# A change to a kernel

A Trainium2 kernel in raw Bass. Each change is traced through the code before it is run; then its result is given, and at the end why.

## The inputs

From the reference program:

~~~python
D_MODEL = 1024
BATCH = 1
SEQ = 512
DEPTH = 2
GROUP_WIDTH = D_MODEL // 4
N_GROUP_HEADS = 4
HEAD_DIM = GROUP_WIDTH // N_GROUP_HEADS
SC_KERNEL = 3
CF_KERNEL = 31
FFN_KERNEL = 3
MOBA_BLOCK = 256
MOBA_TOPK = 3
QUERY_BLOCK = 128
ROPE_THETA = 500000.0
ROPE_DIM = HEAD_DIM // 4
MLA_Q_RANK = 3 * GROUP_WIDTH // 2
MLA_KV_RANK = GROUP_WIDTH // 2
MLA_NOPE_DIM = HEAD_DIM
MLA_ROPE_DIM = HEAD_DIM // 2
MLA_V_DIM = HEAD_DIM
D_FF = ((8 * D_MODEL // 3 + 127) // 128) * 128
EPS = 1e-6
NEG = -1e30
SC_COLS = 3 * GROUP_WIDTH
CF_COLS = 2 * GROUP_WIDTH
MOBA_COLS = 3 * GROUP_WIDTH
MLA_COLS = MLA_Q_RANK + MLA_KV_RANK + MLA_ROPE_DIM
IN_COLS = SC_COLS + CF_COLS + MOBA_COLS + MLA_COLS
SPLITS = (SC_COLS, SC_COLS + CF_COLS, SC_COLS + CF_COLS + MOBA_COLS)
MIX_WIDTH = 4 * GROUP_WIDTH
kernel_name = "hybrid_parallel_conv_moba_mla_block"
_drawn_inputs = setup_inputs
def setup_inputs(seed: int = 0) -> dict:
    key = jax.random.key(seed)
    ks = jax.random.split(key, 20)
    f32 = jnp.float32
    def nrm(k, shape, scale):
        return jax.random.normal(k, shape, f32) * scale
    def gain(k, shape):
        return 1.0 + 0.02 * jax.random.normal(k, shape, f32)
    L = DEPTH
    return {
        "x": jax.random.normal(ks[0], (BATCH, SEQ, D_MODEL), f32),
        "norm_mix_pre": gain(ks[1], (L, D_MODEL)),
        "norm_mix_post": gain(ks[2], (L, D_MODEL)),
        "norm_ffn_pre": gain(ks[3], (L, D_MODEL)),
        "norm_ffn_post": gain(ks[4], (L, D_MODEL)),
        "w_in": nrm(ks[5], (L, D_MODEL, IN_COLS), D_MODEL ** -0.5),
        "conv_a": nrm(ks[6], (L, SC_KERNEL, GROUP_WIDTH), SC_KERNEL ** -0.5),
        "conv_b": nrm(ks[7], (L, CF_KERNEL, GROUP_WIDTH), CF_KERNEL ** -0.5),
        "conv_b_bias": nrm(ks[8], (L, GROUP_WIDTH), 0.01),
        "ln_b_gain": gain(ks[9], (L, GROUP_WIDTH)),
        "ln_b_bias": nrm(ks[10], (L, GROUP_WIDTH), 0.01),
        "mla_q_norm": gain(ks[11], (L, MLA_Q_RANK)),
        "mla_kv_norm": gain(ks[12], (L, MLA_KV_RANK)),
        "w_uq": nrm(ks[13], (L, MLA_Q_RANK, N_GROUP_HEADS * (MLA_NOPE_DIM + MLA_ROPE_DIM)), MLA_Q_RANK ** -0.5),
        "w_ukv": nrm(ks[14], (L, MLA_KV_RANK, N_GROUP_HEADS * (MLA_NOPE_DIM + MLA_V_DIM)), MLA_KV_RANK ** -0.5),
        "w_out": nrm(ks[15], (L, MIX_WIDTH, D_MODEL), MIX_WIDTH ** -0.5),
        "w_ffn_up": nrm(ks[16], (L, D_MODEL, 2 * D_FF), D_MODEL ** -0.5),
        "conv_ffn": nrm(ks[17], (L, FFN_KERNEL, 2 * D_FF), FFN_KERNEL ** -0.5),
        "w_ffn_down": nrm(ks[18], (L, D_FF, D_MODEL), D_FF ** -0.5),
    }
def setup_inputs(seed=0):
    import zlib
    import numpy as np
    out = dict(_drawn_inputs(seed))
    spreads = {}
    factors = {'norm_ffn_post': 3.274,
     'conv_b_bias': 4.33,
     'ln_b_gain': 10.462,
     'ln_b_bias': 35.045,
     'mla_q_norm': 8.0,
     'mla_kv_norm': 8.0}
    for name, (base, spread) in spreads.items():
        noise = np.random.default_rng([zlib.crc32(name.encode()), seed]).standard_normal(out[name].shape)
        drawn = base * np.exp(spread * noise) if base else spread * noise
        out[name] = __import__('jax').numpy.asarray(drawn.astype(out[name].dtype))
    for name, factor in factors.items():
        out[name] = (out[name] * factor).astype(out[name].dtype)
    return out
~~~

## The kernel

This version passes the check below. Parts that the changes do not touch are left out, as marked.

~~~python
import concourse.bass as bass
from concourse import mybir
from contextlib import ExitStack
P = 128
T = 512
TC = T // P
D = 1024
KD = D // P
HALF = D // 2
DEPTH = 2
GW = 256
HEADS = 4
DH = 64
MLA_ROPE = 32
MLA_QK = DH + MLA_ROPE
Q_RANK, KV_RANK = 384, 128
D_FF = 2816
NF = D_FF // P
EPS = 1e-6
MASKED = -1e30
MOBA_SCALE = DH ** -0.5
MLA_SCALE = MLA_QK ** -0.5
CF_TAPS, SC_TAPS, FFN_TAPS = 31, 3, 3
# ... lines 24 to 28 left out
SMALL = []
# ... lines 30 to 34 left out
NSMALL = _at
VC = {n: a for n, a, _ in SMALL}
VC["conv_ffn"] = NSMALL
NVEC = NSMALL + FFN_TAPS * 2 * NF
HALFROWS = NVEC // 2
W_IN_COLS = ([CF0 + GW, CF0, CF0 + GW + P, CF0 + P]
# ... lines 41 to 45 left out
U_VAL = 8
U_KR = 11
U_UKV, U_UR, U_UQ = 21, 22, 23
U_OUT = 24
U_UP = U_OUT + 2 * KD
U_DOWN = U_UP + 2 * NF
NU = U_DOWN + 2 * NF
RAW, SPLIT = 3, 4
LEAD = 3
assert NU % SPLIT == 0
G_CF, G_QK, G_V, G_CKV, G_KR, G_CQ, G_SC = 0, 4, 8, 10, 11, 12, 15
G_MK, G_MV, G_MR, G_MQ, G_PV = 21, 23, 25, 26, 28
G_UP = 36
NG = G_UP + 2 * NF
STAT, SCORE0, PT_BANKS = 4, 5, (2, 3)
RING = (0, 1, 2, 3, 5, 6)
CF_BANK = 7
LATENT_BANKS = (5, 3, 6, 7, 0, 1, 2)
PV_BANKS = (0, 1, 7)
UP_BANKS = (4, 5, 6, 7)
MIX, FFN = 0, 1
def bank_of(g):
    if g < G_MK:
        return RING[g % len(RING)]
    if g < G_PV:
        return LATENT_BANKS[g - G_MK]
    if g < G_UP:
        return PV_BANKS[(g - G_PV) % 3]
    return UP_BANKS[(g - G_UP) % 4]
def bank_user(g):
    if bank_of(g) == CF_BANK:
        return None
    return max(u for u in range(g) if bank_of(u) == bank_of(g))
def y_bank(stage, c):
    return (4 + 2 * c) % 8 if stage == MIX else 2 * c
EVENTS = ["ckv", "cq", "ln"]
SQUARES = dict(ckv=1, cq=3, ln=2)
WIDTH = dict(ckv=KV_RANK, cq=Q_RANK, ln=GW)
NEV = len(EVENTS)
NSQ = sum(SQUARES.values())
NADD = NSQ - NEV
def squares_before(ev):
    return sum(SQUARES[e] for e in EVENTS[:EVENTS.index(ev)])
def adds_before(ev):
    return sum(SQUARES[e] - 1 for e in EVENTS[:EVENTS.index(ev)])
RMS_ORDER = [("y", 0), ("y", 1), ("x", 0), ("x", 1), ("y", 2), ("y", 3), ("x", 2), ("x", 3)]
def rms_no(l, stage, what, c):
    if l < 0:
        return c
    if (l, stage) == (DEPTH - 1, FFN):
        return TC + l * 16 + 8 + c
    return TC + l * 16 + stage * 8 + RMS_ORDER.index((what, c))
CF_VECTOR = {3: 2, 4: 1, 5: 1, 6: 1, 7: 1, 8: 4, 9: 4, 10: 4, 11: 2, 12: 4, 13: 4, 14: 3}
CF_SCALAR = {3: 1, **{g: 3 for g in range(4, 14)}}
assert sum(CF_VECTOR.values()) == CF_TAPS and sum(CF_SCALAR.values()) == CF_TAPS
N_ATT = 2 * HEADS * TC
NPROB = 3
TRAIL = 3
VALUES_AFTER = (3, 5, 6)
ATT_TAIL = TRAIL + 5
def hybrid_trunk_kernel(nc, inp, rope_tables, out):
# ... lines 107 to 109 left out
    ALU = mybir.AluOpType
    ACT = mybir.ActivationFunctionType
    def fp(ap):
        return ap.bitcast(f32)
    with ExitStack() as ctx:
        def sem(name):
            return ctx.enter_context(nc.semaphore(name))
        at = [-(-nc.sbuf_base // 32) * 32]
        def place(name, shape, dt, offset=None, width=4):
            size = width
            for n in shape[1:]:
                size *= n
            if offset is None:
                offset = at[0]
                at[0] += -(-size // 32) * 32
            return nc.alloc_sbuf_tensor_at(name, shape, dt, offset=offset)
# ... lines 126 to 128 left out
        hid = place("hid", [P, NF, 2, T], f32r)
        SLOT = 2 * T * 4
# ... lines 131 to 137 left out
        vec_all = place("vec_all", [P, DEPTH, NVEC], f32)
        var = place("var", [P, TC], f32)
        rstd = place("rstd", [P, TC], f32)
        ln_var = place("ln_var", [P, TC], f32)
        ln_rstd = place("ln_rstd", [P, TC], f32)
        power = place("power", [P, TC], f32)
        ssq = place("ssq", [P, 16], f32)
        rms_v = place("rms_v", [P, 16], f32)
        rms_r = place("rms_r", [P, 16], f32)
        negmax = place("negmax", [P, N_ATT], f32)
        rowsum = place("rowsum", [P, N_ATT], f32)
        rowinv = place("rowinv", [P, N_ATT], f32)
        tmp_at = at[0]
# ... lines 151 to 157 left out
        th = place("th", [P, T], f32, tmp_at + 4096)
        yt = place("yt", [P, 2, HALF], f32, tmp_at)
        xs = place("xs", [P, 2, D], f32, tmp_at + 4096)
        junk = place("junk", [P, D], bf16, tmp_at + 12288, width=2)
        assert tmp_at + 14336 <= nc.sbuf_usable_end, (tmp_at + 14336, nc.sbuf_usable_end)
        Y_SLOT = dict(a=0, b=2, c=4, d=6)
        QM, KM, VM, VL, CQN, CKVN, PT = 8, 10, 12, 14, 16, 19, 16
        def slot(n):
            return slots_at + n * SLOT
        vm = hid[:, VM:VM + 2, :, :].rearrange("p a b t -> p (a b t)").rearrange("p (s c d) -> p s c d", s=2, c=TC)
        vl = hid[:, VL:VL + 2, :, :].rearrange("p a b t -> p (a b t)").rearrange("p (s c d) -> p s c d", s=2, c=TC)
        pt_early = hid[:, PT:PT + 2, :, :].rearrange("p a b t -> p (a b t)")\
            .rearrange("p (n s k t) -> p n s k t", n=2, s=2, k=2)
        pt_late = hid[:, PT + 2:PT + 6, :, :].rearrange("p a b t -> p (a b t)")\
            .rearrange("p (n s k t) -> p n s k t", n=2, s=2, k=4)
        def pt_of(h, c, s):
            tile = pt_early if c < 2 else pt_late
            return tile[:, h % 2, s, 0:c + 1, (c % 2) * P:(c % 2 + 1) * P]
        cf_u = place("cf_u", [P, 2, T + CF_TAPS - 1], f32, slot(VL))
        sc_w = place("sc_w", [P, T], f32, slot(VL) + 5120)
        rot = place("rot", [P, 2, T], f32, slot(Y_SLOT["d"]))
        shuf = place("shuf", [P, T], f32, slot(Y_SLOT["d"] + 1))
        cf_th = place("cf_th", [P, 2, T], f32, slot(Y_SLOT["c"]))
        kr = place("kr", [P, 2, T], f32r, slot(Y_SLOT["c"] + 1))
        ml_rot = place("ml_rot", [P, T], f32, slot(Y_SLOT["d"]))
        ml_shuf = place("ml_shuf", [P, T], f32, slot(Y_SLOT["d"]) + 4 * T)
        ln_sq = place("ln_sq", [P, 2, T], f32, slot(Y_SLOT["d"] + 1))
        ml_rope = place("ml_rope", [P, 2, T], f32r, slot(Y_SLOT["d"] + 1))
        cf_tmp = place("cf_tmp", [P, 2, T], f32, slot(CQN + 2))
        lat = place("lat", [P, 4, T], f32, slot(20))
        rows = place("rows", [P, DEPTH, 2, P], f32, slot(4))
        gains = [place("gain_mix", [P, 2, D], f32, slot(QM)), place("gain_ffn", [P, 2, D], f32, slot(0))]
        ml_q = [xn[:, h, :, :] for h in range(HEADS)]
        ml_k = [xn[:, HEADS + h, :, :] for h in range(HEADS)]
        ps = ctx.enter_context(nc.psum_tensor("ps", [P, 8, T], f32))
        EV_BANK = dict(ckv=STAT, cq=STAT, ln=CF_BANK)
        EV_SQ = dict(ckv=sq, cq=sq, ln=ln_sq)
        EV_VAR = dict(ckv=var, cq=var, ln=ln_var)
        EV_RSTD = dict(ckv=rstd, cq=rstd, ln=ln_rstd)
        x_in = [sem(f"x_in{c}") for c in range(TC)]
        rows_in = sem("rows_in")
        gain_in = sem("gain_in")
        rope_in = sem("rope_in")
        raw_in = [sem(f"raw_in{s}") for s in range(RAW)]
        ident_set = sem("ident_set")
        hi_done = sem("hi_done")
        lo_done = sem("lo_done")
        vt_done = sem("vt_done")
        vec_set = sem("vec_set")
        ssq_done = sem("ssq_done")
        rms_var = sem("rms_var")
        rms_rstd = sem("rms_rstd")
# ... lines 210 to 244 left out
        rot_hi = sem("rot_hi")
        qk_ready = sem("qk_ready")
# ... lines 247 to 254 left out
        kr_taken = sem("kr_taken")
        kr_done = sem("kr_done")
        kr_hi = sem("kr_hi")
        kr_lo = sem("kr_lo")
        kr_placed = sem("kr_placed")
        keys_moved = sem("keys_moved")
        queries_moved = sem("queries_moved")
        rope_ready = sem("rope_ready")
        rope_placed = sem("rope_placed")
        qn_hi = sem("qn_hi")
        qn_ready = sem("qn_ready")
        kn_hi = sem("kn_hi")
        kn_ready = sem("kn_ready")
        q_taken = sem("q_taken")
        score_done = sem("score_done")
# ... lines 270 to 308 left out
        def unit_shape(u):
            if u in (U_VAL, U_VAL + 1):
                return 4, 2 * P
            if u == U_KR:
                return KD, MLA_QK
            if u == U_UKV:
                return 1, 2 * GW
            if u in (U_UR, U_UQ):
                return 3, P if u == U_UR else GW
            return (KD, P) if u < U_OUT or U_UP <= u < U_DOWN else (1, D)
        ROWS = 2 * (KD - 1) + 2 * (NF - 1)
# ... lines 320 to 335 left out
        def weights(u):
            nk, n = unit_shape(u)
            return wsp[:, u % SPLIT, :, 0:nk * n].rearrange("p s (k n) -> p s k n", n=n)
        def split_hi(act, l, u):
            l, u = l + u // NU, u % NU
            if l == DEPTH:
                return
            nk, n = unit_shape(u)
            r, turn = (l * NU + u) % RAW, (l * NU + u) // RAW
            act.wait_ge(raw_in[r], 16 * (turn + 1))
            if l * NU + u >= SPLIT:
                s, count = released(*divmod(l * NU + u - SPLIT, NU))
                act.wait_ge(s, count)
            act.activation(wsp[:, u % SPLIT, 0, 0:nk * n], raw[:, r, 0:nk * n], ACT.Copy).then_inc(hi_done, 1)
        def split_lo(eng, l, u):
            l, u = l + u // NU, u % NU
            if l == DEPTH:
                return
            nk, n = unit_shape(u)
            eng.wait_ge(hi_done, l * NU + u + 1)
            eng.tensor_tensor(wsp[:, u % SPLIT, 1, 0:nk * n], raw[:, (l * NU + u) % RAW, 0:nk * n],
                              fp(wsp[:, u % SPLIT, 0, 0:nk * n]), ALU.subtract).then_inc(lo_done, 1)
        def col(l, name, c=0):
            a = VC[name] + c
            return vec_all[:, l, a:a + 1]
        def xn_at(c, q, s):
            return xn[:, 4 * q:4 * q + 4, s, c * P:(c + 1) * P]
        def xt_at(stage, c, q):
            return ps[:, y_bank(stage, c) + q, :].rearrange("p (k t) -> p k t", t=P)
        def norm_no(l, stage):
            return 2 * l + stage + 1
        block = ctx.enter_context(nc.Block())
        @block.sync
        def _(sp):
            x_v = inp["x"][0, :, :].rearrange("(c p) f -> p c f", p=P)
            def load_x(c):
                sp.dma_start(x[:, c, :], x_v[:, c, :]).then_inc(x_in[c], 16)
            def load(l, u):
                if l * NU + u >= RAW:
                    sp.wait_ge(lo_done, l * NU + u - RAW + 1)
                src, nk, n = weight_source(l, u)
                r = (l * NU + u) % RAW
                dst = raw[:, r, 0:nk * n].rearrange("p (k n) -> p k n", n=n)
                sp.dma_start(dst, src).then_inc(raw_in[r], 16)
            def load_gain(stage, i, name, l):
                sp.dma_start(gains[stage][:, i, :], inp[name][l, :].partition_broadcast(P)).then_inc(gain_in, 16)
            def place_heads(l):
                sp.wait_ge(group_done, l * NG + G_MK)
                sp.wait_ge(kr_lo, l + 1)
                for h in (1, 3):
                    sp.dma_start(fp(ml_k[h][DH:MLA_QK, :, :]), fp(kr[DH:MLA_QK, :, :])).then_inc(kr_placed, 16)
                sp.wait_ge(kn_ready, l * 2 + 2)
                for h in (1, 3):
                    sp.dma_start(fp(ml_k[h][0:DH, :, :]), fp(ml_k[h - 1][DH:P, :, :])).then_inc(keys_moved, 16)
                sp.wait_ge(qn_ready, l * 2 + 2)
                for h in (1, 3):
                    sp.dma_start(fp(ml_q[h][0:DH, :, :]), fp(ml_q[h - 1][DH:P, :, :])).then_inc(queries_moved, 16)
                sp.wait_ge(keys_moved, (l + 1) * 32)
                for h in (0, 2):
                    sp.dma_start(fp(ml_k[h][DH:MLA_QK, :, :]), fp(kr[DH:MLA_QK, :, :])).then_inc(kr_placed, 16)
                sp.wait_ge(rope_ready, l + 1)
                sp.wait_ge(queries_moved, (l + 1) * 32)
                for h in range(HEADS):
                    r0 = MLA_ROPE * h
                    sp.dma_start(fp(ml_q[h][DH:MLA_QK, :, :]), fp(ml_rope[r0:r0 + MLA_ROPE, :, :])).then_inc(rope_placed, 16)
            load_x(0)
            load_x(1)
            load(0, 0)
            load_x(2)
            load(0, 1)
            load_x(3)
            load(0, 2)
            for table, tile in zip(rope_tables, (rope_c, rope_d)):
                sp.dma_start(tile[:, :, :], table.rearrange("s p t -> p s t")).then_inc(rope_in, 16)
            for l in range(DEPTH):
                for u in range(NU):
# ... lines 412 to 416 left out
                    if u == U_OUT + 4:
                        sp.wait_ge(score_done, l * N_ATT + N_ATT // 2)
                        load_gain(MIX, 0, "norm_mix_post", l)
                        load_gain(MIX, 1, "norm_ffn_pre", l)
                    if u == U_DOWN + NF + 5:
                        sp.wait_ge(row_done, l * ROWS + 2 * (KD - 1) + NF - 1 + 2)
                        load_gain(FFN, 0, "norm_ffn_post", l)
                        if l + 1 < DEPTH:
# ... lines 425 to 431 left out
        def _(pe):
            def product(dst, a, b, start, stop):
                pe.matmul(dst, a[0], b[0], start=start, stop=False, skip_group_check=True)
                pe.matmul(dst, a[0], b[1], start=False, stop=False, skip_group_check=True)
                return pe.matmul(dst, a[1], b[0], start=False, stop=stop, skip_group_check=True)
            def pair(tile, rows_=slice(0, P)):
                return tile[rows_, 0, :], tile[rows_, 1, :]
            def weights_ready(l, u):
                pe.wait_ge(lo_done, l * NU + u + 1)
            def dense(u, bank, rhs, m=P, c0=0, cols=slice(0, T), ks=None):
                w = weights(u)
                nk = len(rhs)
                for k in ks or range(nk):
                    last = product(ps[0:m, bank, cols], (w[:, 0, k, c0:c0 + m], w[:, 1, k, c0:c0 + m]), rhs[k],
                                   k == 0, k == nk - 1)
                return last
# ... lines 448 to 477 left out
            def bank_taken_over(l, g):
                user = bank_user(g)
                if user is not None:
                    bank_free(l, user)
            def transposes_x(n, stage, c):
                pe.wait_ge(xs_done, n * TC + c + 1)
                for q in range(2):
                    for i in range(4):
                        k = 4 * q + i
                        last = pe.transpose(xt_at(stage, c, q)[:, i, :], xs[:, c % 2, k * P:(k + 1) * P], ident[:, :])
                    last.then_inc(xt_done, 1)
# ... lines 489 to 528 left out
            def spread(ev, l):
                pe.wait_ge(rstd_done, l * NEV + EVENTS.index(ev) + 1)
                for c in range(TC):
                    last = pe.matmul(ps[:, EV_BANK[ev], c * P:(c + 1) * P], EV_RSTD[ev][:, c:c + 1].to_broadcast([P, P]),
                                     ident[:, :], start=True, stop=True)
                last.then_inc(spread_done, 1)
# ... lines 535 to 543 left out
            for l in range(DEPTH):
# ... lines 545 to 608 left out
                def scores(t):
                    h, c = divmod(t, TC)
                    if t < 2:
                        bank_free(l, (G_MK, G_MV)[t])
                    else:
                        pe.wait_ge(masked, l * N_ATT + t - 1)
                    if h < HEADS:
                        r0 = DH * (h % 2)
                        q, k = hid[:, QM + h // 2], hid[:, KM + h // 2]
                        r = slice(r0, r0 + DH)
                    else:
                        if c == 0:
                            if t == N_ATT // 2:
                                pe.wait_ge(keys_moved, (l + 1) * 32)
                                pe.wait_ge(queries_moved, (l + 1) * 32)
                                pe.wait_ge(kr_placed, (l + 1) * 64)
                                pe.wait_ge(rope_placed, (l + 1) * 64)
                        q, k = ml_q[h - HEADS], ml_k[h - HEADS]
                        r = slice(0, MLA_QK)
                    n = (c + 1) * P
                    product(ps[:, SCORE0 + t % 2, 0:n], (q[r, 0, c * P:n], q[r, 1, c * P:n]),
                            (k[r, 0, 0:n], k[r, 1, 0:n]), True, True).then_inc(score_done, 1)
                def transposes(t):
                    c = t % TC
                    pe.wait_ge(prob_done, l * N_ATT + t + 1)
                    if t >= 2:
                        pe.wait_ge(pt_ready, l * N_ATT + t - 1)
                    else:
                        bank_free(l, (G_MQ + 1, G_MK + 1)[t])
                    for kc in range(c + 1):
                        last = pe.transpose(ps[:, PT_BANKS[t % 2], kc * P:(kc + 1) * P],
                                            prob[:, t % NPROB, kc * P:(kc + 1) * P], ident[:, :])
                    last.then_inc(pt_done, 1)
# ... lines 642 to 659 left out
                def keep_clock():
                    pe.matmul(ps[:, STAT, :], hid[:, QM, 0, 0:P], hid[:, KM, 0, :], start=True, stop=True,
                              skip_group_check=True)
# ... lines 663 to 701 left out
        def _(pool):
            pool.memset(ident[:, :], 0.0).then_inc(ident_set, 1)
            pool.memset(causal[:, :], 0.0).then_inc(ident_set, 1)
            pool.memset(ones[:, :], 1.0).then_inc(ident_set, 1)
            pool.wait_ge(ident_set, 3)
            pool.affine_select(out=ident[:, :], in_=ident[:, :], compare_op=ALU.not_equal, fill=1.0, base=0,
                               pattern=[[-1, P]], channel_multiplier=1).then_inc(ident_set, 1)
            pool.affine_select(out=causal[:, T - P:T], in_=causal[:, T - P:T], compare_op=ALU.is_ge, fill=MASKED,
                               base=0, pattern=[[-1, P]], channel_multiplier=1).then_inc(ident_set, 1)
            pool.memset(power[:, :], -0.5).then_inc(ident_set, 1)
            pool.wait_ge(ident_set, 6)
            def sums(ev, l):
                for k in range(1, SQUARES[ev]):
                    pool.wait_ge(sq_done, l * NSQ + squares_before(ev) + k + 1)
                    if k > 1:
                        pool.wait_ge(add_done, l * NADD + adds_before(ev) + k - 1)
                    tile = EV_SQ[ev]
                    pool.tensor_tensor(tile[:, 0, :], tile[:, 0, :], tile[:, 1, :], ALU.add).then_inc(add_done, 1)
            def rsqrt(ev, l):
                pool.wait_ge(var_done, l * NEV + EVENTS.index(ev) + 1)
                pool.tensor_tensor(EV_RSTD[ev][:, :], EV_VAR[ev][:, :], power[:, :], ALU.pow).then_inc(rstd_done, 1)
            def token_rsqrt(n):
                i = n % 16
                pool.wait_ge(rms_var, n + 1)
                pool.tensor_tensor(rms_r[:, i:i + 1], rms_v[:, i:i + 1], power[:, 0:1], ALU.pow).then_inc(rms_rstd, 1)
            for c in range(TC):
                token_rsqrt(rms_no(-1, FFN, "x", c))
            for l in range(DEPTH):
                for j in range(1, CF_TAPS):
                    pool.wait_ge(cf_prod, l * CF_TAPS + j + 1)
                    if j > 1:
                        pool.wait_ge(cf_sum, l * (CF_TAPS - 1) + j - 1)
                    pool.tensor_tensor(cf_out[:, 1, :], cf_out[:, 1, :], cf_tmp[:, j % 2, :], ALU.add)\
                        .then_inc(cf_sum, 1)
# ... lines 736 to 763 left out
        def _(dve):
            class Steps:
                n = 0
                def mark(self, ins):
                    ins.then_inc(v_step, 1)
                    self.n += 1
                def wait(self):
                    dve.wait_ge(v_step, self.n)
            st = Steps()
            def own(s, count):
                dve.wait_ge(s, count)
            def group_ready(g, l):
                dve.wait_ge(group_done, l * NG + g + 1)
            def token_var(n):
                i = n % 16
                dve.wait_ge(ssq_done, n + 1)
                dve.tensor_scalar(rms_v[:, i:i + 1], ssq[:, i:i + 1], 1.0 / D, EPS, ALU.mult, ALU.add)\
                   .then_inc(rms_var, 1)
            def token_scale(n):
                dve.wait_ge(rms_rstd, n + 1)
                return rms_r[:, n % 16:n % 16 + 1]
            def update(l, stage, c):
                n = l * 2 * TC + stage * TC + c
                r = token_scale(rms_no(l, stage, "y", c))
                b = y_bank(stage, c)
                if n:
                    own(x_done, n)
                dve.scalar_tensor_tensor(yt[:, :, :], ps[:, b:b + 2, :], r,
                                         gains[stage][:, 0, :].rearrange("p (b f) -> p b f", f=HALF),
                                         ALU.mult, ALU.mult).then_inc(yt_done, 1)
                own(yt_done, n + 1)
                dve.tensor_tensor(x[:, c, :], x[:, c, :], yt[:, :, :].rearrange("p b f -> p (b f)"), ALU.add)\
                   .then_inc(x_done, 1)
            def normed(l, stage, c):
                n = norm_no(l, stage)
                r = token_scale(rms_no(l, stage, "x", c))
                if n * TC + c >= 2:
                    dve.wait_ge(xt_done, (n * TC + c - 2) * 2 + 2)
                dve.scalar_tensor_tensor(xs[:, c % 2, :], x[:, c, :], r, gains[stage][:, 1, :], ALU.mult, ALU.mult)\
                   .then_inc(xs_done, 1)
            def normed_lo(l, stage, c):
                n = norm_no(l, stage)
                for q in range(2):
                    dve.wait_ge(xh_done, (n * TC + c) * 2 + q + 1)
                    dve.tensor_tensor(xn_at(c, q, 1), xt_at(stage, c, q), fp(xn_at(c, q, 0)), ALU.subtract)\
                       .then_inc(xl_done, 1)
            def vectors(l):
                dve.wait_ge(vt_done, l + 1)
                st.mark(dve.tensor_copy(vec_all[:, l, :], ps[:, 5 + l, 0:NVEC]))
                st.wait()
                a = VC["conv_b"]
                dve.tensor_scalar(vec_all[:, l, a:a + 2 * CF_TAPS], ps[:, 5 + l, a:a + 2 * CF_TAPS], 0.5, None,
                                  ALU.mult).then_inc(vec_set, 1)
            def start(c):
                return rms_no(-1, FFN, "x", c)
# ... lines 819 to 837 left out
            def event_var(ev, l):
                dve.wait_ge(stat_done, l * NEV + EVENTS.index(ev) + 1)
                dve.tensor_scalar(EV_VAR[ev][:, :], ps[:, EV_BANK[ev], 0:TC], 1.0 / WIDTH[ev], EPS, ALU.mult, ALU.add)\
                   .then_inc(var_done, 1)
            def scale_ready(ev, l):
                dve.wait_ge(spread_done, l * NEV + EVENTS.index(ev) + 1)
            for l in range(DEPTH):
                own(vec_set, l + 1)
                dve.memset(cf_u[:, :, 0:CF_TAPS - 1], 0.0)
                st.mark(dve.memset(sc_u[:, 0:SC_TAPS - 1], 0.0))
                def rotate(e, shuf_, table, half, rows_, g, taken, count):
                    mask = [(j + half) % (2 * half) if j < 2 * half else j for j in range(32)]
                    src = ps[rows_, bank_of(g), :]
                    dve.tensor_tensor(e, src, table[rows_, 0, :], ALU.mult)
                    dve.stream_shuffle(shuf_, src, mask).then_inc(taken, 1)
                    own(taken, count)
                    st.mark(dve.tensor_tensor(shuf_, shuf_, table[rows_, 1, :], ALU.mult))
                    st.wait()
                    return dve.tensor_tensor(e, e, shuf_, ALU.add)
                def rot_lo(n):
                    dve.wait_ge(rot_hi, l * 5 + n + 1)
                    dst, e = hid[:, (QM, KM, QM + 1, KM + 1)[n]], rot[:, n % 2, :]
                    dve.tensor_tensor(dst[:, 1, :], e, fp(dst[:, 0, :]), ALU.subtract).then_inc(qk_ready, 1)
                def group_a_lo(c):
                    dve.wait_ge(y_hi, l * 4 + 3 * c + 1)
                    dst = hid[:, Y_SLOT["a"] + c]
                    dve.tensor_tensor(dst[:, 1, :], sc_w[:, :], fp(dst[:, 0, :]), ALU.subtract).then_inc(y_ready, 1)
                cf_j = 0
                for g in range(G_MK):
# ... lines 867 to 870 left out
                    if G_V < g <= G_V + 2:
                        i = g - 1 - G_V
                        dve.wait_ge(vm_hi, l * 2 + i + 1)
                        dve.tensor_tensor(vm[:, 1, 2 * i:2 * i + 2, :],
                                          ps[:, bank_of(g - 1), :].rearrange("p (c d) -> p c d", c=2),
                                          fp(vm[:, 0, 2 * i:2 * i + 2, :]), ALU.subtract).then_inc(vm_ready, 1)
                    if g == G_KR + 2:
                        dve.wait_ge(kr_hi, l + 1)
                        dve.tensor_tensor(kr[DH:MLA_QK, 1, :], rot[DH:MLA_QK, 0, :], fp(kr[DH:MLA_QK, 0, :]),
                                          ALU.subtract).then_inc(kr_lo, 1)
                    if g in (14, 18):
                        event_var("ckv" if g == 14 else "cq", l)
                    if g == 17:
                        scale_ready("ckv", l)
                        dve.tensor_tensor(lat[:, 3, :], lat[:, 3, :], ps[:, STAT, :], ALU.mult).then_inc(lat_norm, 1)
                    if g == 18:
                        dve.wait_ge(lat_hi, l * 4 + 1)
# ... lines 888 to 967 left out
                    for _ in range(CF_VECTOR.get(g, 0)):
# ... lines 969 to 978 left out
                        else:
                            st.wait()
                            dve.scalar_tensor_tensor(cf_out[:, 0, :], cf_u[:, 0, j:j + T], col(l, "conv_b", 2 * j),
                                                     ps[:, CF_BANK, :], ALU.mult, ALU.add).then_inc(cf_conv, 1)
                own(sc_val, l * 2 + 2)
                group_a_lo(1)
                for i in range(2):
                    dve.wait_ge(kn_hi, l * 2 + i + 1)
                    dve.tensor_tensor(ml_k[2 * i][:, 1, :], ps[:, bank_of(G_MK + i), :], fp(ml_k[2 * i][:, 0, :]),
                                      ALU.subtract).then_inc(kn_ready, 1)
                own(y_ready, l * 4 + 4)
                for half in range(2):
                    dve.wait_ge(vl_hi, l * 2 + half + 1)
                    dve.tensor_tensor(vl[:, 1, 2 * half:2 * half + 2, :],
                                      ps[:, bank_of(G_MV + half), :].rearrange("p (c d) -> p c d", c=2),
                                      fp(vl[:, 0, 2 * half:2 * half + 2, :]), ALU.subtract).then_inc(vl_ready, 1)
                group_ready(G_MR, l)
                dve.tensor_tensor(ml_rot[:, :], ps[:, bank_of(G_MR), :], rope_d[:, 0, :], ALU.mult)
                dve.stream_shuffle(ml_shuf[:, :], ps[:, bank_of(G_MR), :], [(j + 16) % 32 for j in range(32)])\
                   .then_inc(q_taken, 1)
                for i in range(2):
                    dve.wait_ge(qn_hi, l * 2 + i + 1)
                    dve.tensor_tensor(ml_q[2 * i][:, 1, :], ps[:, bank_of(G_MQ + i), :], fp(ml_q[2 * i][:, 0, :]),
                                      ALU.subtract).then_inc(qn_ready, 1)
                def head_rows(h):
                    return slice(DH * (h % 2), DH * (h % 2) + DH)
                for t in range(N_ATT + ATT_TAIL):
                    if t < N_ATT:
                        c = t % TC
                        n = (c + 1) * P
                        dve.wait_ge(ident_set, 6)
# ... lines 1010 to 1024 left out
                        dve.wait_ge(pt_hi, l * N_ATT + s + 1)
                        src = ps[:, PT_BANKS[s % 2], 0:(c + 1) * P].rearrange("p (k t) -> p k t", t=P)
                        dve.tensor_tensor(pt_of(s // TC, c, 1), src, fp(pt_of(s // TC, c, 0)), ALU.subtract)\
                           .then_inc(pt_ready, 1)
                    h, r = divmod(t - TRAIL - VALUES_AFTER[2] - 2, TC)
                    if r == 0 and 0 <= h < 2 * HEADS:
                        dst = hid[head_rows(h), Y_SLOT["c"] + h // 2]
                        dve.wait_ge(pv_hi, l * 2 * HEADS + h + 1)
                        dve.tensor_tensor(dst[:, 1, :], ps[head_rows(h), bank_of(G_PV + h), :], fp(dst[:, 0, :]),
                                          ALU.subtract).then_inc(pv_ready, 1)
                dve.wait_ge(lo_done, l * NU + U_OUT + LEAD)
                for n in range(KD):
                    split_lo(dve, l, U_OUT + n + LEAD)
                dve.wait_ge(gain_in, 16 + l * 64 + 32)
                for n in range(KD):
# ... lines 1040 to 1068 left out
                def taps(p, half):
                    j = 2 * p + half
                    cc = c_v if half else c_g
                    bank = bank_of(G_UP + j)
                    dve.wait_ge(tap_done, l * 2 * NF + j + 1)
                    st.mark(dve.scalar_tensor_tensor(cc[:, 1:T], ps[:, bank, 0:T - 1],
                                                     col(l, "conv_ffn", 2 * NF + half * NF + p), cc[:, 1:T],
                                                     ALU.mult, ALU.add))
                    st.wait()
                    dve.scalar_tensor_tensor(cc[:, 2:T], ps[:, bank, 0:T - 2], col(l, "conv_ffn", half * NF + p),
                                             cc[:, 2:T], ALU.mult, ALU.add).then_inc(taps_done, 1)
                def hidden_lo(p):
                    dve.wait_ge(f_hi, l * NF + p + 1)
                    dve.tensor_tensor(hid[:, p, 1, :], c_v[:, :], fp(hid[:, p, 0, :]), ALU.subtract)\
                       .then_inc(f_ready, 1)
# ... lines 1084 to 1136 left out
        def _(act):
# ... lines 1138 to 1141 left out
            def square_x(n, c):
                i = n % 16
                if n:
                    act.wait_ge(ssq_done, n)
                act.activation(junk[:, :], x[:, c, :], ACT.Square, accum_out=ssq[:, i:i + 1]).then_inc(ssq_done, 1)
            def square_y(l, stage, c):
                n = rms_no(l, stage, "y", c)
                i = n % 16
                b = y_bank(stage, c)
                act.wait_ge(ssq_done, n)
                act.wait_ge(y_done, l * 2 * TC + stage * TC + c + 1)
                act.activation(junk[:, :].rearrange("p (b f) -> p b f", f=HALF), ps[:, b:b + 2, :], ACT.Square,
                               accum_out=ssq[:, i:i + 1]).then_inc(ssq_done, 1)
            def square_new(l, stage, c):
                act.wait_ge(x_done, l * 2 * TC + stage * TC + c + 1)
                square_x(rms_no(l, stage, "x", c), c)
            def normed_hi(l, stage, c):
                n = norm_no(l, stage)
                for q in range(2):
                    act.wait_ge(xt_done, (n * TC + c) * 2 + q + 1)
                    act.activation(xn_at(c, q, 0), xt_at(stage, c, q), ACT.Copy).then_inc(xh_done, 1)
            def square(ev, k, src, l):
                if k == 0:
                    if ev != "ln" and (l or EVENTS.index(ev)):
                        act.wait_ge(stat_done, l * NEV + EVENTS.index(ev))
                elif k >= 2:
                    act.wait_ge(add_done, l * NADD + adds_before(ev) + k - 1)
                act.activation(EV_SQ[ev][:, min(k, 1), :], src, ACT.Square).then_inc(sq_done, 1)
            def group_ready(g, l):
                act.wait_ge(group_done, l * NG + g + 1)
# ... lines 1172 to 1184 left out
            normed_hi(-1, FFN, 2)
            normed_hi(-1, FFN, 3)
            for l in range(DEPTH):
                act.wait_ge(vec_set, l + 1)
                def rot_hi_part(n):
                    act.wait_ge(rot_done, l * 5 + n + 1)
                    if n < 4:
                        dst, e = hid[:, (QM, KM, QM + 1, KM + 1)[n]], rot[:, n % 2, :]
                    else:
                        dst, e = ml_rope, ml_rot[:, :]
                    act.activation(dst[:, 0, :], e, ACT.Copy).then_inc(rot_hi, 1)
                def group_a_hi(c):
                    act.wait_ge(sc_val, l * 2 + c + 1)
                    act.activation(hid[:, Y_SLOT["a"] + c, 0, :], sc_w[:, :], ACT.Copy).then_inc(y_hi, 1)
                def latent(j, g):
                    group_ready(g, l)
                    act.activation(lat[:, j, :], ps[:, bank_of(g), :], ACT.Copy).then_inc(lat_in, 1)
                cf_j = 0
                for g in range(G_MK):
                    if g >= 1:
                        split_hi(act, l, g + LEAD)
                    if g in (0, 2):
                        c = g // 2
                        group_ready(g, l)
                        act.activation(rot[:, c, :], ps[:, bank_of(g), :], ACT.Tanh, scale=0.5).then_inc(cf_tanh, 1)
                    if G_QK < g <= G_V:
                        rot_hi_part(g - 1 - G_QK)
                    if G_V < g <= G_V + 2:
                        i = g - 1 - G_V
                        group_ready(g - 1, l)
                        act.activation(vm[:, 0, 2 * i:2 * i + 2, :],
                                       ps[:, bank_of(g - 1), :].rearrange("p (c d) -> p c d", c=2),
                                       ACT.Copy).then_inc(vm_hi, 1)
                    for _ in range(CF_SCALAR.get(g, 0)):
                        j, cf_j = cf_j, cf_j + 1
# ... lines 1220 to 1338 left out
                def first_tap(p, half):
                    j = 2 * p + half
                    group_ready(G_UP + j, l)
                    if p:
                        act.wait_ge(f_ready if half else f_done, l * NF + p)
                    act.activation((c_v if half else c_g)[:, :], ps[:, bank_of(G_UP + j), :], ACT.Copy,
                                   scale=col(l, "conv_ffn", 4 * NF + half * NF + p)).then_inc(tap_done, 1)
                def hidden_hi(p):
                    act.wait_ge(f_done, l * NF + p + 1)
                    act.activation(hid[:, p, 0, :], c_v[:, :], ACT.Copy).then_inc(f_hi, 1)
# ... lines 1349 to 1383 left out
_WEIGHTS = ["x", "w_in", "w_uq", "w_ukv", "w_out", "w_ffn_up", "w_ffn_down",
            "norm_mix_pre", "norm_mix_post", "norm_ffn_pre", "norm_ffn_post"]
ROPE_THETA = 500000.0
def rope_table(dim, first, period, np):
    half = dim // 2
    inv = (1.0 / (np.float32(ROPE_THETA) ** (np.arange(0, dim, 2, dtype=np.float32) / np.float32(dim))))
    ang = np.arange(T, dtype=np.float32)[:, None] * inv.astype(np.float32)[None, :]
    table = np.zeros((2, P, T), np.float32)
    table[0] = 1.0
    for p0 in range(first, P, period):
        for j in range(dim):
            table[0, p0 + j] = np.cos(ang[:, j % half])
            table[1, p0 + j] = np.sin(ang[:, j % half]) * np.float32(-1.0 if j < half else 1.0)
    return table
def kernel(**inputs):
# ... lines 1399 to 1403 left out
    def dram(name, a):
        arrays[name] = a
        return nc.dram_tensor(name, a.shape, mybir.dt.from_np(a.dtype), kind="ExternalInput").ap()
    heads = {"w_uq": np.asarray(inputs["w_uq"]).reshape(DEPTH, Q_RANK, HEADS, MLA_QK),
             "w_ukv": np.asarray(inputs["w_ukv"]).reshape(DEPTH, KV_RANK, HEADS, 2 * DH)}
    by_part = {name: np.concatenate([w[..., 0:DH].reshape(DEPTH, w.shape[1], -1),
                                     w[..., DH:].reshape(DEPTH, w.shape[1], -1)], axis=2)
               for name, w in heads.items()}
    inp = {name: dram(f"in_{name}", np.ascontiguousarray(by_part.get(name, inputs[name]))) for name in _WEIGHTS}
    inp["vectors"] = dram("in_vectors", np.concatenate(
        [np.asarray(inputs[name]).reshape(DEPTH, -1, P) for name in [n for n, _, _ in SMALL] + ["conv_ffn"]], axis=1))
    tables = [dram("rope_moba", rope_table(DH // 4, 0, DH, np)),
              dram("rope_mla", rope_table(MLA_ROPE, 0, MLA_ROPE, np))]
    out = nc.dram_tensor("out_x", (1, T, D), mybir.dt.float32, kind="ExternalOutput").ap()
    hybrid_trunk_kernel(nc, inp, tables, out)
# ... lines 1419 to 1421 left out
~~~

## The check

Each version is built for the chip and then run in the instruction-level simulator with its race detector on. The run must end, and the outputs must be finite and agree with the reference within bounds. A version can fail by a data race, a semaphore race, a deadlock, NaN or inf, wrong values, a read of memory that it has not written, or a refusal by the build. The simulator fills memory that was never written with NaN and refuses most reads of bytes that still belong to an earlier tile.

## Change 1, to the kernel above

~~~diff
--- before.py
+++ after.py
@@ -10,6 +10,7 @@
 DEPTH = 2
 GW = 256
 HEADS = 4
+ROPE_ORDER = (0, 1, 3, 2)
 DH = 64
 MLA_ROPE = 32
 MLA_QK = DH + MLA_ROPE
@@ -141,6 +142,7 @@
         ln_var = place("ln_var", [P, TC], f32)
         ln_rstd = place("ln_rstd", [P, TC], f32)
         power = place("power", [P, TC], f32)
+        head_rows = place("head_rows", [P, 2], f32)
         ssq = place("ssq", [P, 16], f32)
         rms_v = place("rms_v", [P, 16], f32)
         rms_r = place("rms_r", [P, 16], f32)
@@ -161,6 +163,7 @@
         junk = place("junk", [P, D], bf16, tmp_at + 12288, width=2)
         assert tmp_at + 14336 <= nc.sbuf_usable_end, (tmp_at + 14336, nc.sbuf_usable_end)
         Y_SLOT = dict(a=0, b=2, c=4, d=6)
+        QM_OF = (8, 6, 9, 7)
         QM, KM, VM, VL, CQN, CKVN, PT = 8, 10, 12, 14, 16, 19, 16
         def slot(n):
             return slots_at + n * SLOT
@@ -175,20 +178,20 @@
             return tile[:, h % 2, s, 0:c + 1, (c % 2) * P:(c % 2 + 1) * P]
         cf_u = place("cf_u", [P, 2, T + CF_TAPS - 1], f32, slot(VL))
         sc_w = place("sc_w", [P, T], f32, slot(VL) + 5120)
-        rot = place("rot", [P, 2, T], f32, slot(Y_SLOT["d"]))
-        shuf = place("shuf", [P, T], f32, slot(Y_SLOT["d"] + 1))
+        rot = place("rot", [P, 2, T], f32, slot(Y_SLOT["c"]))
+        shuf = place("shuf", [P, T], f32, slot(Y_SLOT["c"] + 1) + 4 * T)
         cf_th = place("cf_th", [P, 2, T], f32, slot(Y_SLOT["c"]))
         kr = place("kr", [P, 2, T], f32r, slot(Y_SLOT["c"] + 1))
-        ml_rot = place("ml_rot", [P, T], f32, slot(Y_SLOT["d"]))
-        ml_shuf = place("ml_shuf", [P, T], f32, slot(Y_SLOT["d"]) + 4 * T)
-        ln_sq = place("ln_sq", [P, 2, T], f32, slot(Y_SLOT["d"] + 1))
-        ml_rope = place("ml_rope", [P, 2, T], f32r, slot(Y_SLOT["d"] + 1))
+        ml_rot = place("ml_rot", [P, T], f32, tmp_at)
+        ml_shuf = place("ml_shuf", [P, T], f32, tmp_at + 4 * T)
+        ln_sq = place("ln_sq", [P, 2, T], f32, slot(CQN))
         cf_tmp = place("cf_tmp", [P, 2, T], f32, slot(CQN + 2))
         lat = place("lat", [P, 4, T], f32, slot(20))
         rows = place("rows", [P, DEPTH, 2, P], f32, slot(4))
         gains = [place("gain_mix", [P, 2, D], f32, slot(QM)), place("gain_ffn", [P, 2, D], f32, slot(0))]
         ml_q = [xn[:, h, :, :] for h in range(HEADS)]
         ml_k = [xn[:, HEADS + h, :, :] for h in range(HEADS)]
+        ml_rope = ml_q[3]
         ps = ctx.enter_context(nc.psum_tensor("ps", [P, 8, T], f32))
         EV_BANK = dict(ckv=STAT, cq=STAT, ln=CF_BANK)
         EV_SQ = dict(ckv=sq, cq=sq, ln=ln_sq)
@@ -200,6 +203,7 @@
         rope_in = sem("rope_in")
         raw_in = [sem(f"raw_in{s}") for s in range(RAW)]
         ident_set = sem("ident_set")
+        head_rows_set = sem("head_rows_set")
         hi_done = sem("hi_done")
         lo_done = sem("lo_done")
         vt_done = sem("vt_done")
@@ -258,9 +262,11 @@
         kr_lo = sem("kr_lo")
         kr_placed = sem("kr_placed")
         keys_moved = sem("keys_moved")
-        queries_moved = sem("queries_moved")
+        query1_moved = sem("query1_moved")
+        query3_moved = sem("query3_moved")
         rope_ready = sem("rope_ready")
-        rope_placed = sem("rope_placed")
+        rope01_placed = sem("rope01_placed")
+        rope2_placed = sem("rope2_placed")
         qn_hi = sem("qn_hi")
         qn_ready = sem("qn_ready")
         kn_hi = sem("kn_hi")
@@ -387,17 +393,23 @@
                 sp.wait_ge(kn_ready, l * 2 + 2)
                 for h in (1, 3):
                     sp.dma_start(fp(ml_k[h][0:DH, :, :]), fp(ml_k[h - 1][DH:P, :, :])).then_inc(keys_moved, 16)
-                sp.wait_ge(qn_ready, l * 2 + 2)
-                for h in (1, 3):
-                    sp.dma_start(fp(ml_q[h][0:DH, :, :]), fp(ml_q[h - 1][DH:P, :, :])).then_inc(queries_moved, 16)
+                sp.wait_ge(qn_ready, l * 2 + 1)
+                sp.dma_start(fp(ml_q[1][0:DH, :, :]), fp(ml_q[0][DH:P, :, :])).then_inc(query1_moved, 16)
                 sp.wait_ge(keys_moved, (l + 1) * 32)
                 for h in (0, 2):
                     sp.dma_start(fp(ml_k[h][DH:MLA_QK, :, :]), fp(kr[DH:MLA_QK, :, :])).then_inc(kr_placed, 16)
                 sp.wait_ge(rope_ready, l + 1)
-                sp.wait_ge(queries_moved, (l + 1) * 32)
-                for h in range(HEADS):
-                    r0 = MLA_ROPE * h
-                    sp.dma_start(fp(ml_q[h][DH:MLA_QK, :, :]), fp(ml_rope[r0:r0 + MLA_ROPE, :, :])).then_inc(rope_placed, 16)
+                sp.wait_ge(query1_moved, (l + 1) * 16)
+                for h in (0, 1):
+                    r0 = MLA_ROPE * ROPE_ORDER.index(h)
+                    sp.dma_start(fp(ml_q[h][DH:MLA_QK, :, :]), fp(ml_rope[r0:r0 + MLA_ROPE, :, :]))\
+                        .then_inc(rope01_placed, 16)
+                sp.wait_ge(qn_ready, l * 2 + 2)
+                sp.wait_ge(rope01_placed, (l + 1) * 32)
+                sp.dma_start(fp(ml_q[3][0:DH, :, :]), fp(ml_q[2][DH:P, :, :])).then_inc(query3_moved, 16)
+                sp.wait_ge(query3_moved, (l + 1) * 16)
+                r0 = MLA_ROPE * ROPE_ORDER.index(2)
+                sp.dma_start(fp(ml_q[2][DH:MLA_QK, :, :]), fp(ml_rope[r0:r0 + MLA_ROPE, :, :])).then_inc(rope2_placed, 16)
             load_x(0)
             load_x(1)
             load(0, 0)
@@ -613,16 +625,18 @@
                     else:
                         pe.wait_ge(masked, l * N_ATT + t - 1)
                     if h < HEADS:
-                        r0 = DH * (h % 2)
-                        q, k = hid[:, QM + h // 2], hid[:, KM + h // 2]
-                        r = slice(r0, r0 + DH)
+                        q, k = hid[:, QM_OF[h]], hid[:, KM + h // 2]
+                        r = slice(0, P)
                     else:
                         if c == 0:
                             if t == N_ATT // 2:
                                 pe.wait_ge(keys_moved, (l + 1) * 32)
-                                pe.wait_ge(queries_moved, (l + 1) * 32)
                                 pe.wait_ge(kr_placed, (l + 1) * 64)
-                                pe.wait_ge(rope_placed, (l + 1) * 64)
+                                pe.wait_ge(query1_moved, (l + 1) * 16)
+                                pe.wait_ge(rope01_placed, (l + 1) * 32)
+                            if h == HEADS + 2:
+                                pe.wait_ge(query3_moved, (l + 1) * 16)
+                                pe.wait_ge(rope2_placed, (l + 1) * 16)
                         q, k = ml_q[h - HEADS], ml_k[h - HEADS]
                         r = slice(0, MLA_QK)
                     n = (c + 1) * P
@@ -710,6 +724,10 @@
                                base=0, pattern=[[-1, P]], channel_multiplier=1).then_inc(ident_set, 1)
             pool.memset(power[:, :], -0.5).then_inc(ident_set, 1)
             pool.wait_ge(ident_set, 6)
+            for e in range(2):
+                for half in range(2):
+                    pool.memset(head_rows[DH * half:DH * half + DH, e:e + 1], float(e == half)).then_inc(head_rows_set, 1)
+                    pool.wait_ge(head_rows_set, 2 * e + half + 1)
             def sums(ev, l):
                 for k in range(1, SQUARES[ev]):
                     pool.wait_ge(sq_done, l * NSQ + squares_before(ev) + k + 1)
@@ -856,8 +874,15 @@
                     return dve.tensor_tensor(e, e, shuf_, ALU.add)
                 def rot_lo(n):
                     dve.wait_ge(rot_hi, l * 5 + n + 1)
-                    dst, e = hid[:, (QM, KM, QM + 1, KM + 1)[n]], rot[:, n % 2, :]
-                    dve.tensor_tensor(dst[:, 1, :], e, fp(dst[:, 0, :]), ALU.subtract).then_inc(qk_ready, 1)
+                    if n % 2:
+                        dst = hid[:, KM + n // 2]
+                        dve.tensor_tensor(dst[:, 1, :], rot[:, 1, :], fp(dst[:, 0, :]), ALU.subtract).then_inc(qk_ready, 1)
+                    else:
+                        for e in range(2):
+                            dst = hid[:, QM_OF[n + e]]
+                            last = dve.scalar_tensor_tensor(dst[:, 1, :], rot[:, 0, :], head_rows[:, e:e + 1],
+                                                            fp(dst[:, 0, :]), ALU.mult, ALU.subtract)
+                        last.then_inc(qk_ready, 1)
                 def group_a_lo(c):
                     dve.wait_ge(y_hi, l * 4 + 3 * c + 1)
                     dst = hid[:, Y_SLOT["a"] + c]
@@ -1000,7 +1025,7 @@
                     dve.wait_ge(qn_hi, l * 2 + i + 1)
                     dve.tensor_tensor(ml_q[2 * i][:, 1, :], ps[:, bank_of(G_MQ + i), :], fp(ml_q[2 * i][:, 0, :]),
                                       ALU.subtract).then_inc(qn_ready, 1)
-                def head_rows(h):
+                def pv_rows(h):
                     return slice(DH * (h % 2), DH * (h % 2) + DH)
                 for t in range(N_ATT + ATT_TAIL):
                     if t < N_ATT:
@@ -1028,9 +1053,9 @@
                            .then_inc(pt_ready, 1)
                     h, r = divmod(t - TRAIL - VALUES_AFTER[2] - 2, TC)
                     if r == 0 and 0 <= h < 2 * HEADS:
-                        dst = hid[head_rows(h), Y_SLOT["c"] + h // 2]
+                        dst = hid[pv_rows(h), Y_SLOT["c"] + h // 2]
                         dve.wait_ge(pv_hi, l * 2 * HEADS + h + 1)
-                        dve.tensor_tensor(dst[:, 1, :], ps[head_rows(h), bank_of(G_PV + h), :], fp(dst[:, 0, :]),
+                        dve.tensor_tensor(dst[:, 1, :], ps[pv_rows(h), bank_of(G_PV + h), :], fp(dst[:, 0, :]),
                                           ALU.subtract).then_inc(pv_ready, 1)
                 dve.wait_ge(lo_done, l * NU + U_OUT + LEAD)
                 for n in range(KD):
@@ -1188,11 +1213,16 @@
                 act.wait_ge(vec_set, l + 1)
                 def rot_hi_part(n):
                     act.wait_ge(rot_done, l * 5 + n + 1)
-                    if n < 4:
-                        dst, e = hid[:, (QM, KM, QM + 1, KM + 1)[n]], rot[:, n % 2, :]
+                    if n == 4:
+                        last = act.activation(ml_rope[:, 0, :], ml_rot[:, :], ACT.Copy)
+                    elif n % 2:
+                        last = act.activation(hid[:, KM + n // 2, 0, :], rot[:, 1, :], ACT.Copy)
                     else:
-                        dst, e = ml_rope, ml_rot[:, :]
-                    act.activation(dst[:, 0, :], e, ACT.Copy).then_inc(rot_hi, 1)
+                        act.wait_ge(head_rows_set, 4)
+                        for e in range(2):
+                            last = act.activation(hid[:, QM_OF[n + e], 0, :], rot[:, 0, :], ACT.Copy,
+                                                  scale=head_rows[:, e:e + 1])
+                    last.then_inc(rot_hi, 1)
                 def group_a_hi(c):
                     act.wait_ge(sc_val, l * 2 + c + 1)
                     act.activation(hid[:, Y_SLOT["a"] + c, 0, :], sc_w[:, :], ACT.Copy).then_inc(y_hi, 1)
@@ -1409,6 +1439,7 @@
     by_part = {name: np.concatenate([w[..., 0:DH].reshape(DEPTH, w.shape[1], -1),
                                      w[..., DH:].reshape(DEPTH, w.shape[1], -1)], axis=2)
                for name, w in heads.items()}
+    by_part["w_uq"][:, :, GW:] = np.concatenate([heads["w_uq"][:, :, h, DH:] for h in ROPE_ORDER], axis=2)
     inp = {name: dram(f"in_{name}", np.ascontiguousarray(by_part.get(name, inputs[name]))) for name in _WEIGHTS}
     inp["vectors"] = dram("in_vectors", np.concatenate(
         [np.asarray(inputs[name]).reshape(DEPTH, -1, P) for name in [n for n, _, _ in SMALL] + ["conv_ffn"]], axis=1))
~~~

### Trace

1. The hunks in order.
   - `ROPE_ORDER = (0, 1, 3, 2)` is new. `head_rows` [P, 2] f32 is new, 8 bytes padded to 32.
   - `QM_OF = (8, 6, 9, 7)` gives each MoBA head a query slot.
   - `rot` moves from slot 6 to slot 4, and `shuf` from slot 7 to the second half of slot 5. `ml_rot` and `ml_shuf` move from slot 6 to `tmp_at`, and `ln_sq` from slot 7 to slot 16. `ml_rope` becomes `ml_q[3]`.
   - `head_rows_set` is new. `queries_moved` and `rope_placed` are each split in two.
   - `place_heads` gets a new order for query and rope DMAs.
   - `scores` takes all 128 rows for MoBA, with new waits at t = 16 and t = 24.
   - Pool gets four memsets. `rot_lo` and `rot_hi_part` write two masked queries for even n.
   - DVE's function `head_rows` becomes `pv_rows`. The host permutes the rope columns of `w_uq`.

2. Masked MoBA queries. For n = 0, ACT writes slots 8 and 6 hi with `scale=head_rows[:, e:e + 1]`. For n = 2 it writes slots 9 and 7. Column 0 of `head_rows` is 1 on partitions 0-63 and 0 on 64-127; column 1 is the reverse. DVE computes `rot * mask - hi`, so masked rows give 0 - 0 = 0. Head 1 contracts slot 6 with `KM + 0` over 128 rows: rows 0-63 add zero times a finite key, and rows 64-127 are head 1. Head 3 uses slot 7 with `KM + 1`. The three-term product keeps its meaning, so the values agree.

3. Is the mask written before it is read? Pool waits 1, 2, 3, 4 after its four memsets. ACT does `act.wait_ge(head_rows_set, 4)`. DVE has no such wait, but `dve.wait_ge(rot_hi, l * 5 + n + 1)` is met only by an ACT instruction issued after that wait. A [P, 1] fp32 scalar is legal on both engines. Both DVE tensor inputs start at partition 0, so the differing-quadrant hang of the Trainium skill's VectorE page does not arise.

4. Counts. `rot_hi` still rises once per n, on the second activation. The skill's PSUM page makes ScalarE and VectorE queues strict FIFO, and the marked instruction is the later of the pair. `qk_ready` still rises once per n, to 4 per layer.

5. Does `head_rows` collide by name? In the DVE function a later `def head_rows` would have made the closure in `rot_lo` read a function, and the rename to `pv_rows` removes that. Both printed DVE uses are renamed. ACT's pv lines are left out and are not guessed at.

6. Slots 6 and 7 before the queries land. Their printed tenants `rot`, `shuf`, `ml_rot`, `ml_shuf`, `ln_sq` and `ml_rope` have all moved. In layer 1 they hold FFN hidden data read by the previous down products. Query n = 0 depends on a rotation of a layer-1 group, which PE issues after those products, and matmuls complete in program order. At the other end, MLA head 4 output lands in slot 6 and head 6 in slot 7 only after scores t >= 16, while the masked queries are last read at t = 7 and t = 15.

7. `rot` in slot 4. `rows` (2048 bytes) is there at the start. The first `rot` write is ACT's tanh at g = 0, after `act.wait_ge(vec_set, l + 1)` and `group_ready`. Could layer 1's rows still be unread? `vectors(l)` uses bank 5 + l, two banks at once, which suits a start that transposes both; the calls are left out. Bank 6 also serves start-up x transposes and g = 5. Nothing printed shows a late transpose.

8. `cf_th` also lies in slot 4. The printed tanh at g = 0, 2 goes to `rot`, so `cf_th` belongs to the later activation of the normed convolution. The last `rot` use is `kr_lo` at g = 13, and `CF_VECTOR` ends at g = 14 with `cf_conv`, later on DVE. Anything derived from the full convolution follows the last `rot` read.

9. `shuf` at `slot(5) + 2048` is the byte range of `kr[:, 1, :]`. The rotation for kr reads `shuf`, then ACT makes `kr_hi` in the first half. DVE writes `kr[DH:MLA_QK, 1, :]` after `dve.wait_ge(kr_hi, l + 1)`. That wait follows from the completed rotation, so the last `shuf` read is over. `kr[:, 0, :]` is disjoint from `shuf`.

10. `ml_rot` and `ml_shuf` take bytes `tmp_at` to `tmp_at + 4096`. The placement of `prob`, `cf_out` and `sq` is left out. DVE has passed `own(y_ready, l * 4 + 4)` before writing `ml_rot`, so the convolution outputs are finished by then. `prob` needs 6144 of the 14336 bytes and would conflict only if it started below `tmp_at + 4096`. `yt` there is written after attention. This stays a moderate unseen risk.

11. `ln_sq` in slot 16 occupies 4096 bytes, the first of the `CQN` slots 16-18. `cf_tmp` is in slot 18 and does not meet it. The question is whether ACT may write normalized cq into slot 16 before PE's ln stat has read `ln_sq`. cq var is at DVE g = 18, and its spread and scale come later. The ln squares need the convolution finished at g = 14. The deciding stat and latent lines are left out (stat is partly left out). `pt_early` also uses slot 16, but attention follows bank 7's release by ln. No printed line shows the bad order, and none rules it out.

12. `ml_rope = ml_q[3]` in `xn[:, 3]`. It derives from group 25, whose `group_done` comes after every normal `xn` projection on PE, so the overwrite is ordered. Rows 0-31 are head 0, 32-63 head 1, 64-95 head 3 and 96-127 head 2. Head 3's rope is already at `DH:MLA_QK`.

13. DMA order. `ml_q[1][0:64]` is copied from `ml_q[0][64:128]` after `qn_ready` 2l + 1. Rope for heads 0 and 1 follows `rope_ready` and `query1_moved`. After `rope01_placed` reaches 32(l + 1), the read of `ml_rope` rows 0-63 is over, and `ml_q[3][0:64]` may be overwritten from `ml_q[2][64:128]`. After `query3_moved`, `ml_q[2][64:96]` takes rows 96-127. Each dependent DMA waits for a full count, as the Trainium skill's DMA page requires.

14. PE waits. At t = 16 it needs `query1_moved` 16(l + 1) and `rope01_placed` 32(l + 1): one and two DMAs per layer. At t = 24, `h == HEADS + 2` and c = 0, it needs `query3_moved` and `rope2_placed` 16(l + 1), one DMA each. Head 3's in-place rope is covered through `rope_ready`. No new SP wait depends on a later score, so no cycle forms.

15. Host side. `by_part["w_uq"]` has shape (2, 384, 384). Columns 256-383 receive four 32-wide blocks in order 0, 1, 3, 2. The table repeats every 32 partitions, so the permutation needs no table change.

16. Space. The only growth is 32 bytes. Printed and implied tiles come near 212,300 bytes against about 212,992 usable, but several sizes and the base are left out, so the total cannot be formed. Growth is small.

17. Weighing. The printed data flow, counts and DMA hazards close. The riskiest new access is `ln_sq` in slot 16 against normalized cq, followed by `ml_rot` at `tmp_at`. For the latter, `own(y_ready, l * 4 + 4)` closes the convolution side. If a fault exists it would most likely be a data race there. The forecast is a pass.

Verdict before the run: it passes the check (chance of passing: 66 in 100).

### Result

The version passed the check. It also gave the right result on a Trainium2 chip.

## Why change 1 passed

A near version failed with a data race:

~~~text
RaceCondition: Serialization hazard (Pool instruction with Q7 core 0 writing SBUF partitions 64-79 then Pool instruction with Q7 core 4 writing SBUF partitions 64-79): the earlier instruction is Pool instruction #15 and engine Pool is only synchronized with Pool instructions through #11 when the current instruction issues; two Q7 cores both reading, or both writing, the same 16 SBUF partitions at the same time can corrupt data and hang the Pool engine (seen on trn2 hardware). Make the Pool engine wait for the earlier instruction's completion before it issues the current one.
Earlier instruction:
[cut]
~~~

From that version to this one:

~~~diff
--- before.py
+++ after.py
@@ -728,4 +728,5 @@
                 for half in range(2):
                     pool.memset(head_rows[DH * half:DH * half + DH, e:e + 1], float(e == half)).then_inc(head_rows_set, 1)
+                    pool.wait_ge(head_rows_set, 2 * e + half + 1)
             def sums(ev, l):
                 for k in range(1, SQUARES[ev]):
~~~

The four memsets of `head_rows` run on Pool and alternate their start partition: `DH * half` is 0, then 64, then 0, then 64. In a Pool compute instruction the Q7 cores are counted from the operand's start partition, so partitions 64-79 belong to core 4 when an operand starts at 0 and to core 0 when it starts at 64. Two neighbouring Pool instructions with different starts can therefore put two cores on the same 16 partitions. The rule comes from the message; the GPSIMD page adds that consecutive Pool instructions are no barrier between cores.

The near version lacks only `pool.wait_ge(head_rows_set, 2 * e + half + 1)`. Its message names core 0 writing partitions 64-79 in Pool instruction #15, then core 4 writing the same partitions, with Pool synchronized only through #11. The core 0 write fits a `head_rows` memset that starts at 64. The later instruction is cut from the message; it is likely a Pool instruction that starts at partition 0 and spans 64-79, such as the first `token_rsqrt`, since the memsets at 0 cover only 64 partitions.

With the line, Pool waits for 1, 2, 3 and 4 after the four memsets, the last wait standing before any `token_rsqrt`. The passing run and the correct chip result agree with that.

The trace in hindsight. The forecast was right. Step 3 held the deciding line, "Pool waits 1, 2, 3, 4 after its four memsets", but used it only to show the mask is written before ACT and DVE read it. The trace never asked whether Pool instructions with different start partitions meet on one core's partitions, and step 17 ranked `ln_sq` and `ml_rot` as the riskiest instead. One detail in step 5 is false: `rot_lo` is called in layer 0 before the later `def head_rows` of the same function has run, so without the rename its closure would have met an unassigned name and the build would have raised an error, not read a function. Its conclusion that the rename removes the collision holds. Steps 7, 8, 10, 11 and 16 rested on left-out lines; the pass settles for the simulator that `rot` in slot 4, `ln_sq` in slot 16 and `ml_rot` at `tmp_at` do not race and that the space suffices.

To carry over. When a change adds Pool compute instructions whose operands start at different partitions, map each one's Q7 cores from its own start, and check that a Pool wait that covers it, or an explicit Pool drain, comes before any later Pool instruction in which a different core also reads, or also writes, the same 16 partitions, including the first one after the added block.
